# A change to a kernel

A Trainium2 kernel in raw Bass. Each change is traced through the code before it is run; then its result is given, and at the end why.

## The inputs

From the reference program:

~~~python
D_MODEL = 1024
BATCH = 1
SEQ = 128
DEPTH = 2
DEC_BATCH = 1
DEC_SEQ = 512
PAST_LEN = 256
GRID_W = 64
Q_BLOCK = 128
ROPE_THETA = 10000.0
EPS = 1e-6
N_MOD = 6
HEAD_DIM = 64
MIX_W = D_MODEL
MLA_HEADS = 6
MLA_NOPE = 32
MLA_ROPE = 32
MLA_V = 64
KV_RANK = 128
GQA_HEADS = 6
GQA_KV_HEADS = 2
GQA_GROUP = GQA_HEADS // GQA_KV_HEADS
DIFF_HEADS = 4
DIFF_QK = 32
DIFF_V = 64
MLA_W = MLA_HEADS * MLA_V
GQA_W = GQA_HEADS * HEAD_DIM
DIFF_W = DIFF_HEADS * DIFF_V
IN_SIZES = (MLA_HEADS * (MLA_NOPE + MLA_ROPE), KV_RANK, MLA_ROPE,
            GQA_HEADS * HEAD_DIM, GQA_KV_HEADS * HEAD_DIM, GQA_KV_HEADS * HEAD_DIM,
            DIFF_HEADS * 2 * DIFF_QK, DIFF_HEADS * 2 * DIFF_QK, DIFF_HEADS * DIFF_V)
IN_COLS = sum(IN_SIZES)
N_GROUPS = 4
EXPERTS_PER_GROUP = 4
N_EXPERTS = N_GROUPS * EXPERTS_PER_GROUP
TOP_K = 2
D_FF_EXPERT = 256
kernel_name = 'hybrid_diffusion_prefix_trunk_step'
~~~

The reference program's inputs, by name, type and shape:

~~~text
x_prompt: float32 [1, 128, 1024]
x_sample: float32 [1, 512, 1024]
c: float32 [1, 1024]
cache_mla_ckv: float32 [1, 2, 256, 128]
cache_mla_krope: float32 [1, 2, 256, 32]
cache_gqa_k: float32 [1, 2, 256, 2, 64]
cache_gqa_v: float32 [1, 2, 256, 2, 64]
cache_diff_k: float32 [1, 2, 256, 4, 2, 32]
cache_diff_v: float32 [1, 2, 256, 4, 64]
c_ctx: float32 [1024]
norm1_g: float32 [2, 1024]
norm2_g: float32 [2, 1024]
w_mod: float32 [2, 1024, 6144]
b_mod: float32 [2, 6144]
w_in: float32 [2, 1024, 1952]
mla_kv_norm_g: float32 [2, 128]
mla_w_uk: float32 [2, 128, 6, 32]
mla_w_uv: float32 [2, 128, 6, 64]
gqa_q_norm_g: float32 [2, 64]
gqa_k_norm_g: float32 [2, 64]
diff_lambda: float32 [2, 4, 32]
diff_norm_g: float32 [2, 64]
w_out: float32 [2, 1024, 1024]
moe_w_group: float32 [2, 1024, 4]
moe_b_group: float32 [2, 4]
moe_w_router: float32 [2, 1024, 16]
moe_b_router: float32 [2, 16]
moe_w_gate: float32 [2, 16, 1024, 256]
moe_w_up: float32 [2, 16, 1024, 256]
moe_w_down: float32 [2, 16, 256, 1024]
final_norm_g: float32 [1024]
~~~

## The kernel

This version passes the check below. Parts that the changes do not touch are left out, as marked.

~~~python
from contextlib import ExitStack, nullcontext
import numpy as np
import concourse.bass as bass
from concourse import mybir
F32 = mybir.dt.float32
I32 = mybir.dt.int32
ALU = mybir.AluOpType
ACT = mybir.ActivationFunctionType
AX = mybir.AxisListType
P = 128
D = 1024
KC = D // P
DEPTH = 2
T_CTX, T_LAT, PAST = 128, 512, 256
NT = (T_CTX + T_LAT) // P
# ... lines 16 to 20 left out
FF = 256
NE, NGRP, EPG = 16, 4, 4
BLK = [(0, 512), (512, 928), (928, 1440), (1440, 1952)]
N_PAIR = 2 * NT * P
N_ET = (N_PAIR + NE * (P - 1)) // P
N_SLOT = N_ET * P
MIN_ET = -(-N_PAIR // P)
# ... lines 28 to 42 left out
    if h < HM:
        return h * 64
    if h < HM + HG:
        j, g = divmod(h - HM, GKV)
        return 384 + (g * GJ + j) * 64
    return 768 + ((h - HM - HG) // 2) * 64
MAPS_OF_BLOCK = [[h for h in range(N_UNIT) if score_map(h)[0] == b] for b in range(8)]
WO_COLS = [(0, 384), (384, 768), (768, 1024)]
RING = 4
N_MOD = 12
MOD_MID = 6
def ring_uses():
    uses = [("mod", 0, j) for j in range(N_MOD)]
    for l in range(DEPTH):
        uses += [("in", l, b) for b in range(len(BLK))]
        uses += [("out", l, b) for b in range(len(WO_COLS))]
        if l + 1 < DEPTH:
            uses += [("mod", l + 1, j) for j in range(MOD_MID)]
        uses += [("moe", l, i) for i in range(N_ET)]
        if l + 1 < DEPTH:
            uses += [("mod", l + 1, j) for j in range(MOD_MID, N_MOD)]
# ... lines 64 to 71 stand in the diff
    mod_rows = scratch("mod_rows", (DEPTH, 2, 6 * D))
    h_rows = scratch("h_rows", (NT * P, D))
    slot_token = scratch("slot_token", (N_SLOT, 1), I32)
    y_rows = scratch("y_rows", (N_SLOT, D))
    ctx = ExitStack()
    with ctx:
        def sb(name, cols, dt=F32):
            return ctx.enter_context(nc.sbuf_tensor(name, [P, cols], dt))
        def sem(name):
            return ctx.enter_context(nc.semaphore(name))
        x = sb("x", NT * D)
        hT_region = sb("hT_region", KC * NT * P)
        ring = sb("ring", RING * 4096)
        arena = sb("arena", 6 * KEYS + NU * 768 + NT * D)
        qz = sb("qz", 12 * P)
        work = sb("work", 3072)
        k_tok = sb("k_tok", 2 * 640)
        ckvT = sb("ckvT", P)
        ident = sb("ident", P)
        ones = sb("ones", P)
        tri = sb("tri", P)
# ... lines 93 to 121 left out
        ps = ctx.enter_context(nc.psum_tensor("ps", [P, 8, 512], F32))
        x_t = [x[:, t * D:(t + 1) * D] for t in range(NT)]
        hT = hT_region[:].rearrange("p (c n) -> p c n", c=KC)
        slot = [ring[:, s * 4096:(s + 1) * 4096] for s in range(RING)]
# ... lines 126 to 136 left out
        y_out = [arena[:, 13312 + 1024 * s:13312 + 1024 * (s + 1)] for s in range(2)]
        hg = [hT_region[:, 1024 * s:1024 * (s + 1)] for s in range(2)]
        hgT = [hT_region[:, 2048 + 1024 * s:2048 + 1024 * (s + 1)].rearrange("p (c n) -> p c n", c=KC)
# ... lines 140 to 151 left out
        sig = [work[:, 256 * s:256 * (s + 1)] for s in range(2)]
        hid = [work[:, 512 + 256 * s:512 + 256 * (s + 1)] for s in range(2)]
        hidT = [work[:, 1024 + 256 * s:1024 + 256 * (s + 1)].rearrange("p (c n) -> p c n", c=2)
                for s in range(2)]
        pair_q = [[qz[:, (2 * s + i) * P:(2 * s + i + 1) * P] for i in range(2)] for s in range(2)]
        quad_q = [[qz[:, (4 + 4 * s + i) * P:(5 + 4 * s + i) * P] for i in range(4)] for s in range(2)]
        ss1, rs1 = small[:, 0:5], small[:, 5:10]
        ss9, rs9 = small[:, 10:19], small[:, 20:29]
        inv9 = small[:, 30:39]
        mx = small[:, 40:42]
        negm = small[:, 42:44]
        sums = small[:, 44:84]
        rec = small[:, 84:86]
        lam4 = small[:, 86:90]
        lam = small[:, 90:91]
        ss4, rs4 = small[:, 92:96], small[:, 96:100]
        dsc = small[:, 100:101]
        ss2, rs2 = small[:, 104:109], small[:, 109:114]
        ssf, rsf = small[:, 114:119], small[:, 119:124]
        k_view = [k_tok[:, 640 * s:640 * (s + 1)] for s in range(2)]
        def mod_row(j):
            q, k = divmod(j % 8, 2)
            return modrow[32 * q:32 * q + 2, k * 512:(k + 1) * 512]
# ... lines 175 to 181 stand in the diff
        s_modbias = sem("s_modbias")
        s_rowout = [sem(f"s_rowout{s}") for s in range(3)]
        s_modcol = sem("s_modcol")
        s_ctxout = sem("s_ctxout")
        s_gate1 = sem("s_gate1")
        s_bcast = sem("s_bcast")
        s_hout = sem("s_hout")
        s_scatter = sem("s_scatter")
        s_idx = sem("s_idx")
        s_hg = [[sem(f"s_hg{l}_{s}") for s in range(2)] for l in range(DEPTH)]
        s_yout = [[sem(f"s_yout{l}_{s}") for s in range(2)] for l in range(DEPTH)]
        s_yin = [sem(f"s_yin{s}") for s in range(2)]
        s_fill = sem("s_fill")
        s_final = sem("s_final")
        c_const = sem("c_const")
        c_cond = sem("c_cond")
        c_e = sem("c_e")
        x_ready = sem("x_ready")
        mod_done = sem("mod_done")
        mod_evac = sem("mod_evac")
# ... lines 202 to 207 left out
        z_done = sem("z_done")
# ... lines 209 to 230 left out
        lam_e = sem("lam_e")
        ss4_ready = sem("ss4_ready")
        rs4_ready = sem("rs4_ready")
        o_ready = sem("o_ready")
        oT_done = sem("oT_done")
        oT_evac_d = sem("oT_evac_d")
        oT_evac_a = sem("oT_evac_a")
        wo_done = sem("wo_done")
        xo_done = sem("xo_done")
        ss2_ready = sem("ss2_ready")
        rs2_ready = sem("rs2_ready")
        h2_ready = sem("h2_ready")
        h2T_done = sem("h2T_done")
        h2T_evac_d = sem("h2T_evac_d")
        h2T_evac_a = sem("h2T_evac_a")
        rt_done = sem("rt_done")
        lg_ready = sem("lg_ready")
        r_sub = sem("r_sub")
        r_exp = sem("r_exp")
        r_mask = sem("r_mask")
# ... lines 251 to 267 stand in the diff
        N_Q = NT * 8
        N_S = NT * N_UNIT
        N_S5 = (NT - 1) * N_UNIT
        block = ctx.enter_context(nc.Block())
        def row_b(v, n, parts=P):
            return v.unsqueeze(0).to_broadcast([parts, n])
        def key_norm_rows(pool, l, t, rsqrt):
            pool.wait_ge(ss9_ready, l * NT + t + 1)
            rsqrt(rs9, ss9, 9).then_inc(rs9_ready, 1)
            if t == 0:
                pool.wait_ge(k_ready, l * NT + 1)
                pool.wait_ge(z_used_a, l * 3 * NT + 3)
                kb = k_view[0]
                for dst, src in (
                        (o["new_mla_ckv"][0, l], kb[:, 0:128]),
                        (o["new_mla_krope"][0, l], kb[:, 160:192]),
                        (o["new_gqa_k"][0, l].rearrange("s g n -> s (g n)"), kb[:, 256:384]),
                        (o["new_diff_k"][0, l].rearrange("s h k n -> s (h k n)"), kb[:, 384:640]),
                        (o["new_gqa_v"][0, l].rearrange("s g n -> s (g n)"), V[:, 2, 384:512]),
                        (o["new_diff_v"][0, l].rearrange("s h n -> s (h n)"), V[:, 2, 512:768])):
# ... lines 288 to 297 stand in the diff
        tiles_used = {}
        def load_tiles_used(eng, l):
            eng.wait_ge(experts_ready, l + 1)
# ... lines 301 to 312 stand in the diff
            RT[0] += n
            return v
        def v3(v, n):
            return v.rearrange("p (t n) -> p t n", n=n)
        def v4(v):
            return v.rearrange("p (t g e) -> p t g e", t=NT, g=NGRP)
        r_gm, r_gs, r_gex, r_gtop = rt(5), rt(20), rt(20), rt(5)
        r_t1, r_t2, r_t3, r_og = rt(20), rt(20), rt(5), rt(20)
        r_sel, r_es, r_m1, r_m2, r_o1, r_o2 = rt(80), rt(20), rt(5), rt(5), rt(20), rt(20)
        r_es2, r_d, r_ex2, r_den = rt(20), rt(5), rt(5), rt(5)
        r_O1, r_O2, r_M = rt(80), rt(80), rt(80)
        r_cn, r_rank, r_big, r_add = rt(80), rt(80), rt(400), rt(80)
        r_c, r_nt, r_incl, r_excl = rt(16), rt(16), rt(16), rt(16)
        r_sl, r_ex = rt(10), rt(N_ET)
# ... lines 327 to 365 stand in the diff
                             a[name][l].rearrange("(p c) n -> p c n", c=KC)[:, :, c0:c1]
                             ).then_inc(w_landed[g % RING], 16)
        @block.gpsimd
        def _(pool):
            dma = pool.dma_start
            dma(x_t[0], a["x_prompt"][0]).then_inc(s_setup_dma, 16)
            dma(x[:, D:].rearrange("p (t n) -> p t n", t=NT - 1),
                a["x_sample"][0].rearrange("(t p) n -> p t n", p=P)).then_inc(s_setup_dma, 16)
            for l in range(DEPTH):
                for k in range(2):
                    dma(mod_rows[l, k], a["b_mod"][l]).then_inc(s_modbias, 16)
            dma(rope[:].rearrange("p (t n) -> p t n", t=NT),
                a["rope_table"].rearrange("(t p) n -> p t n", p=P)).then_inc(s_setup_dma, 16)
            for v in (ident[:], wuk[:], qz[:], k_tok[:], idx[:]):
                pool.memset(v, 0.0 if v is not None and v.dtype == F32 else 0)
            pool.memset(tri[:], 1.0)
            pool.memset(ones[:], 1.0)
            pool.memset(le[:], 1.0)
            pool.memset(lt[:], 1.0)
            pool.memset(negh[:], -0.5)
# ... lines 386 to 405 left out
            pool.sem_inc(c_const, 1)
# ... lines 407 to 410 left out
            def mod_store(l, j):
                pool.wait_ge(mod_evac, l * N_MOD + j + 1)
# ... lines 413 to 423 left out
            for l in range(DEPTH):
# ... lines 425 to 457 left out
                if l == 0:
                    for j in range(N_MOD):
# ... lines 460 to 468 left out
                if l == 0:
                    dma(y_rows[MIN_ET * P:, :].rearrange("(i p) n -> p i n", p=P),
                        x_t[0].unsqueeze(1).to_broadcast([P, N_ET - MIN_ET, D])).then_inc(s_fill, 16)
# ... lines 472 to 487 left out
                dma(gain_b, row_b(a["norm2_g"][l], D)).then_inc(s_bcast, 16)
                for t in range(NT):
                    pool.wait_ge(ss2_ready, l * NT + t + 1)
                    rsqrt(rs2[:, t:t + 1], ss2[:, t:t + 1], 1).then_inc(rs2_ready, 1)
                    pool.wait_ge(h2_ready, l * NT + t + 1)
                    dma(h_rows[t * P:(t + 1) * P, :], h2).then_inc(s_hout, 16)
                if l + 1 < DEPTH:
                    mod_store(l + 1, 0)
                pool.wait_ge(slots_ready, l + 1)
                for k in range(2):
                    for t in range(NT):
                        c = k * NT + t
                        pool.indirect_dma_start(
                            out=slot_token, out_offset=bass.IndirectOffsetOnAxis(ap=slots_i[:, c:c + 1], axis=0),
                            in_=tok_id[:, t:t + 1], in_offset=None).then_inc(s_scatter, 16)
                pool.wait_ge(s_scatter, l * 160 + 160)
                dma(idx[:], slot_token.rearrange("(i p) one -> p (i one)", p=P), allow_slow_non_contiguous=True).then_inc(s_idx, 16)
                pool.wait_ge(s_idx, l * 16 + 16)
                pool.wait_ge(s_hout, l * 80 + 80)
                if l == 0:
# ... lines 508 to 522 stand in the diff
                            in_offset=bass.IndirectOffsetOnAxis(ap=idx[:, i:i + 1], axis=0)
                        ).then_inc(s_hg[l][i % 2], 16)
                    if i >= 2:
                        y_store(i - 2)
                    if i == 1 and l + 1 < DEPTH:
                        for j in range(1, MOD_MID):
                            mod_store(l + 1, j)
                        mod_columns(l + 1)
                y_store(N_ET - 2)
                y_store(N_ET - 1)
# ... lines 533 to 539 stand in the diff
                    for k in range(2):
                        pool.indirect_dma_start(
                            out=y_in[t % 2][k], out_offset=None, in_=y_rows,
                            in_offset=bass.IndirectOffsetOnAxis(ap=slots_i[:, k * NT + t:k * NT + t + 1], axis=0)
                        ).then_inc(s_yin[t % 2], 16)
                if l + 1 < DEPTH:
                    for j in range(MOD_MID, N_MOD):
                        mod_store(l + 1, j)
            dma(gain_b, row_b(a["final_norm_g"], D)).then_inc(s_final, 16)
            for t in range(NT):
                pool.wait_ge(f_ss, t + 1)
                rsqrt(rsf[:, t:t + 1], ssf[:, t:t + 1], 1).then_inc(f_rs, 1)
            for t in range(NT):
                pool.wait_ge(f_out, t + 1)
                dst = o["y_prompt"][0] if t == 0 else o["y_sample"][0, (t - 1) * P:t * P, :]
                dma(dst, x_t[t]).then_inc(s_final, 16)
            pool.wait_ge(s_final, 16 * (NT + 1))
            pool.wait_ge(s_ctxout, DEPTH * 96)
        @block.scalar
        def _(act):
            for k, src in enumerate((a["c_ctx"], a["c"][0])):
# ... lines 561 to 563 left out
            def mod_copy(l, j):
                act.wait_ge(mod_done, l * N_MOD + j + 1)
                if j >= 8:
                    act.wait_ge(s_rowout[0], 64 * (l + 1))
                elif l >= 1:
                    act.wait_ge(s_rowout[j // 4], 64 * l)
                    act.wait_ge(s_rowout[2], 64 * l)
                act.activation(mod_row(j), ps[0:2, 2 + j % 2, :], ACT.Copy).then_inc(mod_evac, 1)
            for j in range(N_MOD):
                mod_copy(0, j)
            for l in range(DEPTH):
# ... lines 575 to 580 left out
                def hT_copy(t):
                    act.wait_ge(hT_done, l * 2 * NT + 2 * t + 2)
                    act.wait_ge(a1_ready, l + 1)
                    for q in range(4):
                        c = 4 + q
                        k = min(t, 1)
                        last = act.activation(hT[:, c, t * P:(t + 1) * P], ps[:, 7, q * P:(q + 1) * P],
                                              ACT.Identity, bias=mod_c[:, 0, k, c:c + 1],
                                              scale=mod_c[:, 1, k, c:c + 1])
                    last.then_inc(hT_evac, 1)
                def z_copies(t):
                    act.wait_ge(z_used_d, l * 4 * NT + 4 * t + 1)
                    act.activation(q_tok[t][:, 0:384].rearrange("p (h n) -> p h n", h=HM)[:, :, 0:32],
                                   ps[:, 0, 0:384].rearrange("p (h n) -> p h n", h=HM)[:, :, 0:32],
                                   ACT.Copy).then_inc(z_used_a, 1)
                    act.wait_ge(z_used_d, l * 4 * NT + 4 * t + 3)
                    act.activation(V[:, 2 + t, 384:512], ps[:, 2, 128:256], ACT.Copy).then_inc(z_used_a, 1)
                    act.wait_ge(z_used_d, l * 4 * NT + 4 * t + 4)
                    act.activation(V[:, 2 + t, 512:768], ps[:, 3, 256:512], ACT.Copy).then_inc(z_used_a, 1)
                def key_copies_a(u):
                    act.wait_ge(k1_done, l * NU + u + 1)
                    act.wait_ge(k2_done, l * NU + u + 1)
                    act.activation(ckvT[:], ps[:, 4, 0:128], ACT.Copy)
                    act.activation(kT[:, 3:6, KCOL[u]:KCOL[u] + P],
                                   ps[:, 4, 128:512].rearrange("p (j n) -> p j n", j=3),
                                   ACT.Copy).then_inc(kA_evac, 1)
                def key_copies_b(u):
                    act.wait_ge(k2_done, l * NU + u + 2)
                    act.activation(kT[:, 0:3, KCOL[u]:KCOL[u] + P],
                                   ps[:, 5, 0:384].rearrange("p (j n) -> p j n", j=3), ACT.Copy)
                    act.activation(V[:, u, 0:384], ps[:, 6, 0:384], ACT.Copy).then_inc(kB_evac, 1)
# ... lines 612 to 632 left out
                def query_copies(gb):
# ... lines 634 to 636 left out
                    if b < 6:
                        act.activation(pair_q[b % 2][1][64:128, :], src[64:128, :], ACT.Copy).then_inc(qz_a, 1)
                    else:
                        act.activation(quad_q[b % 2][2][64:96, :], src[64:96, :], ACT.Copy)
                        act.activation(quad_q[b % 2][3][96:128, :], src[96:128, :], ACT.Copy).then_inc(qz_a, 1)
# ... lines 642 to 657 left out
                def probsT(n):
# ... lines 659 to 662 left out
                    act.activation(prT[n % 2][:, 384:768], ps[:, 5, 0:384], ACT.Copy).then_inc(pt5_evac, 1)
# ... lines 664 to 677 left out
                def oT_copy(t):
                    act.wait_ge(oT_done, l * 2 * NT + 2 * t + 2)
                    act.activation(hT[:, 4:8, t * P:(t + 1) * P],
                                   ps[:, 5, :].rearrange("p (c n) -> p c n", c=4), ACT.Copy).then_inc(oT_evac_a, 1)
# ... lines 682 to 688 left out
                def h2T_copy(t):
                    act.wait_ge(h2T_done, l * 2 * NT + 2 * t + 2)
                    if t >= 1:
                        act.wait_ge(rt_done, l * NT + t)
                    act.activation(h2T[:, 4:8, :], ps[:, 7, :].rearrange("p (c n) -> p c n", c=4),
                                   ACT.Copy).then_inc(h2T_evac_a, 1)
                oT_copy(0)
                for t in range(NT):
                    if t + 1 < NT:
                        oT_copy(t + 1)
                    norm2_sums(t)
                    h2T_copy(t)
                act.wait_ge(r_sub, 2 * l + 1)
                act.activation(r_gex, r_gs, ACT.Exp).then_inc(r_exp, 1)
                act.wait_ge(r_sub, 2 * l + 2)
                act.activation(r_ex2, r_d, ACT.Exp).then_inc(r_exp, 1)
                if l + 1 < DEPTH:
                    for j in range(MOD_MID):
                        mod_copy(l + 1, j)
                load_tiles_used(act, l)
# ... lines 709 to 725 stand in the diff
                    for j in range(MOD_MID, N_MOD):
                        mod_copy(l + 1, j)
            for t in range(NT):
                act.wait_ge(x_ready, DEPTH * NT + t + 1)
                act.activation(work[:, 1024 * (t % 2):1024 * (t % 2 + 1)], x_t[t], ACT.Square, scale=D ** -0.5,
                               accum_out=ssf[:, t:t + 1]).then_inc(f_ss, 1)
                act.drain()
        @block.vector
        def _(dve):
            tt, ts, stt, cp = dve.tensor_tensor, dve.tensor_scalar, dve.scalar_tensor_tensor, dve.tensor_copy
            red = dve.tensor_reduce
            dve.wait_ge(c_e, 1)
            ts(cond_e[:], cond_e[:], 1.0, None, ALU.add)
            dve.drain()
            dve.reciprocal(cond_e[:], cond_e[:])
            dve.drain()
            tt(silu_c[:], cond[:], cond_e[:], ALU.mult).then_inc(c_cond, 1)
            dve.wait_ge(c_const, 1)
            dve.wait_ge(s_setup_dma, 64)
            dve.sem_inc(x_ready, NT)
            dve.sem_inc(o_evac, 1)
            for l in range(DEPTH):
                dve.wait_ge(s_modcol, l * 32 + 32)
                dve.wait_ge(s_small, (l + 1) * (16 * N_SMALL_IN))
                for k in range(2):
                    last = stt(mod_c[:, 1, k, :], mod_c[:, 1, k, :], 1.0, n1col[:], ALU.add, ALU.mult)
                last.then_inc(a1_ready, 1)
# ... lines 753 to 755 left out
                def hT_copy(t):
                    dve.wait_ge(hT_done, l * 2 * NT + 2 * t + 1)
                    for c in range(4):
                        k = min(t, 1)
                        last = ts(hT[:, c, t * P:(t + 1) * P], ps[:, 7, c * P:(c + 1) * P],
                                  mod_c[:, 1, k, c:c + 1], mod_c[:, 0, k, c:c + 1], ALU.mult, ALU.add)
                    last.then_inc(hT_evac, 1)
                def rotate(t, src, H, w, outs):
# ... lines 764 to 766 left out
                    C = rope_c[:, 0:n].rearrange("p (h k w) -> p h k w", h=H, k=2)
                    S = rope_s[:, 0:n].rearrange("p (h k w) -> p h k w", h=H, k=2)
# ... lines 769 to 772 left out
                    for o_ in outs:
                        tt(o_[:, :, 0:w], C[:, :, 0, :], S[:, :, 1, :], ALU.subtract)
                        last = tt(o_[:, :, w:2 * w], S[:, :, 0, :], C[:, :, 1, :], ALU.add)
                    dve.drain()
                    return last
                def z_block(t, b):
                    dve.wait_ge(z_done, l * 4 * NT + 4 * t + b + 1)
# ... lines 780 to 782 left out
                    if b == 0:
# ... lines 784 to 789 left out
                        cp(junk[:, 0:128], z[:, 384:512])
# ... lines 791 to 795 left out
                    elif b == 1:
# ... lines 797 to 799 left out
                        cp(junk, qv)
# ... lines 801 to 813 left out
                    elif b == 2:
                        kv = z[:, 0:128]
                        cp(junk[:, 0:128], kv)
# ... lines 817 to 829 left out
                    else:
# ... lines 831 to 840 left out
                        dve.sem_inc(k_ready, 1)
# ... lines 842 to 863 left out
                def query_copies(gb):
# ... lines 865 to 867 left out
                    if b < 6:
                        cp(pair_q[b % 2][0][0:64, :], src[0:64, :]).then_inc(qz_d, 1)
                    else:
                        cp(quad_q[b % 2][0][0:32, :], src[0:32, :])
                        cp(quad_q[b % 2][1][32:64, :], src[32:64, :]).then_inc(qz_d, 1)
# ... lines 873 to 885 left out
                def probsT(n):
# ... lines 887 to 890 left out
                    cp(prT[n % 2][:, 0:w], ps[:, 4, 0:w]).then_inc(pt4_evac, 1)
# ... lines 892 to 945 left out
                def oT_copy(t):
                    dve.wait_ge(oT_done, l * 2 * NT + 2 * t + 1)
                    cp(hT[:, 0:4, t * P:(t + 1) * P],
                       ps[:, 4, :].rearrange("p (c n) -> p c n", c=4)).then_inc(oT_evac_d, 1)
                def x_add(t, b):
# ... lines 951 to 955 left out
                    dve.wait_ge(wo_done, l * 15 + n + 1)
# ... lines 957 to 971 left out
                def h2T_copy(t):
# ... lines 973 to 975 left out
                    cp(h2T[:, 0:4, :], ps[:, 6, :].rearrange("p (c n) -> p c n", c=4)).then_inc(h2T_evac_d, 1)
# ... lines 977 to 1040 left out
                cp(r_cn, ps[:, 6, 128:208])
                cp(r_rank, ps[:, 6, 256:336])
# ... lines 1043 to 1060 left out
                dve.drain()
                red(r_incl, b5, AX.X, ALU.add)
                dve.drain()
                b6 = r_big[0:1, 0:N_ET * NE].rearrange("p (i e) -> p i e", e=NE)
                tt(b6, r_incl[0:1, :].unsqueeze(1).to_broadcast([1, N_ET, NE]),
                   iota_t[0:1, :].unsqueeze(2).to_broadcast([1, N_ET, NE]), ALU.is_le)
                tt(r_excl, r_incl, r_nt, ALU.subtract)
                dve.drain()
                red(r_ex[0:1, :], b6, AX.X, ALU.add)
                stt(v3(r_rank, NE), r_excl.unsqueeze(1).to_broadcast([P, NT, NE]), float(P), v3(r_rank, NE),
                    ALU.mult, ALU.add)
                dve.drain()
                cp(experts_i[0:1, N_ET:N_ET + 1], r_incl[0:1, NE - 1:NE])
                dve.drain()
                ts(experts_i[0:1, 0:N_ET], r_ex[0:1, :], float(NE - 1), None, ALU.min).then_inc(experts_ready, 1)
                tt(r_O1, r_O1, r_rank, ALU.mult)
                tt(r_O2, r_O2, r_rank, ALU.mult)
                dve.drain()
                red(r_sl[:, 0:NT], v3(r_O1, NE), AX.X, ALU.add)
                red(r_sl[:, NT:2 * NT], v3(r_O2, NE), AX.X, ALU.add)
                dve.drain()
# ... lines 1082 to 1096 stand in the diff
                        dve.drain()
# ... lines 1098 to 1119 stand in the diff
                    if i >= 1:
                        hiddenT(i - 1)
                    if i < N_ET:
                        hidden(i)
                    if i >= 1:
                        y_copy(i - 1)
                    if i + 1 < N_ET:
                        rows_in(i + 1)
                for t in range(NT):
                    n = (3, 2)[t % 2]
                    dve.wait_ge(s_yin[t % 2], l * (32 * n) + 32 * (t // 2 + 1))
                    y1, y2 = y_in[t % 2]
                    ts(y1, y1, rout_w[:, t:t + 1], None, ALU.mult)
                    dve.drain()
                    stt(y1, y2, rout_w[:, NT + t:NT + t + 1], y1, ALU.mult, ALU.add)
                    dve.drain()
                    tt(y1, y1, gate2b[:, min(t, 1), :], ALU.mult)
                    dve.drain()
                    tt(x_t[t], x_t[t], y1, ALU.add).then_inc(x_ready, 1)
                    dve.drain()
            dve.wait_ge(s_final, 16)
# ... lines 1141 to 1144 left out
        def _(pe):
# ... lines 1146 to 1148 left out
            pe.sem_inc(k2_done, 1)
            pe.sem_inc(hT_evac, 1)
            pe.sem_inc(kA_evac, 1)
            pe.sem_inc(kB_evac, 1)
            pe.wait_ge(c_cond, 1)
            def mod_chunk(l, j):
                g = USE_AT["mod", l, j]
                pe.wait_ge(w_landed[g % RING], USE_CUM[g])
                if l * N_MOD + j >= 1:
                    pe.wait_ge(mod_evac, max(l * N_MOD + j - 1, 1))
                w = slot[g % RING].rearrange("p (c n) -> p c n", c=KC)
                for c in range(KC):
                    last = mm(ps[0:2, 2 + j % 2, :], silu_v[:, :, c], w[:, c, :],
                              start=(c == 0), stop=(c == KC - 1))
                last.then_inc(mod_done, 1)
            for j in range(N_MOD):
                mod_chunk(0, j)
            pe.wait_ge(c_const, 1)
            for l in range(DEPTH):
                w_slots = {}
                def landed(kind, i):
                    g = USE_AT[kind, l, i]
                    pe.wait_ge(w_landed[g % RING], USE_CUM[g])
                    return slot[g % RING]
                def hT_round(t, r):
                    pe.wait_ge(xn_ready, l * NT + t + 1)
                    pe.wait_ge(hT_evac, l * 2 * NT + 2 * t + r + 1)
                    for q in range(4):
                        last = tr(ps[:, 7, q * P:(q + 1) * P], xn[t % 2][:, 4 * r + q:D:KC])
                    last.then_inc(hT_done, 1)
                def z_block(t, b):
                    if t == 0:
                        w_slots["in", b] = landed("in", b)
                        if b == 0:
                            pe.wait_ge(mod_evac, (l + 1) * N_MOD)
# ... lines 1184 to 1191 left out
                    for c in range(KC):
                        last = mm(ps[:, b, 0:n], hT[:, c, t * P:(t + 1) * P], w[:, c, :],
                                  start=(c == 0), stop=(c == KC - 1))
                    last.then_inc(z_done, 1)
# ... lines 1196 to 1245 left out
                def scores(n):
                    t, h = divmod(n, N_UNIT)
                    b, part, plane, _, _ = score_map(h)
# ... lines 1249 to 1262 left out
                def probsT(n):
# ... lines 1264 to 1271 left out
                    for c in range(3):
                        last = tr(ps[:, 4, c * P:(c + 1) * P], pr[n % 2][:, c * P:(c + 1) * P])
                    last.then_inc(pt4_done, 1)
                    if n > N_UNIT:
                        pe.wait_ge(pt5_evac, l * N_S5 + n - N_UNIT)
                    for c in range(3):
                        last = tr(ps[:, 5, c * P:(c + 1) * P], pr[n % 2][:, (3 + c) * P:(4 + c) * P])
                    last.then_inc(pt5_done, 1)
                def values(n):
# ... lines 1281 to 1287 left out
                    for c, u in enumerate(units):
                        last = mm(ps[:, 6, (n % 2) * 64:(n % 2 + 1) * 64], prT[n % 2][:, c * P:(c + 1) * P],
                                  V[:, u, vc:vc + 64], start=(c == 0), stop=(c == len(units) - 1))
                    last.then_inc(pv_done, 1)
# ... lines 1292 to 1306 left out
                def oT_round(t, r):
# ... lines 1308 to 1313 left out
                    for q in range(4):
                        last = tr(ps[:, 4 + r, q * P:(q + 1) * P], q_tok[t][:, 4 * r + q:D:KC])
                    last.then_inc(oT_done, 1)
                def out_block(t, b):
                    n = 3 * t + b
                    if t == 0:
                        w_slots["out", b] = landed("out", b)
# ... lines 1321 to 1328 left out
                    for c in range(KC):
                        last = mm(ps[:, n % 4, 0:w_], hT[:, c, t * P:(t + 1) * P], w[:, c, :],
                                  start=(c == 0), stop=(c == KC - 1))
                    last.then_inc(wo_done, 1)
                def h2T_rounds(t):
# ... lines 1334 to 1341 left out
                    for r in range(2):
                        for q in range(4):
                            last = tr(ps[:, 6 + r, q * P:(q + 1) * P], h2[:, 4 * r + q:D:KC])
                        last.then_inc(h2T_done, 1)
                def router(t):
# ... lines 1347 to 1349 left out
                    for c in range(KC):
                        last = mm(ps[:, 6, 0:20], h2T[:, c, :], w[:, c, :], start=(c == 0), stop=(c == KC - 1))
                    last.then_inc(rt_done, 1)
# ... lines 1353 to 1356 left out
                    if t + 1 < NT:
                        oT_round(t + 1, 0)
                    if t >= 1:
                        h2T_rounds(t - 1)
                    out_block(t, 1)
                    if t + 1 < NT:
                        oT_round(t + 1, 1)
                    if t >= 1:
                        router(t - 1)
                    out_block(t, 2)
                h2T_rounds(NT - 1)
                router(NT - 1)
                pe.wait_ge(xo_done, l * 15 + 15)
                if l + 1 < DEPTH:
                    mod_chunk(l + 1, 0)
                pe.wait_ge(r_mask, l + 1)
                pe.wait_ge(lg_ready, l * NT + NT)
                mm(ps[:, 6, 128:208], ones[:], r_M, start=True, stop=True)
                mm(ps[:, 6, 256:336], tri[:], r_M, start=True, stop=True).then_inc(r_count, 1)
                def rows_T(i):
# ... lines 1377 to 1428 stand in the diff
                load_tiles_used(pe, l)
                rows_T(0)
                for i in range(N_ET + 1):
                    if i >= 1:
                        hidden_T(i - 1)
                    if i < N_ET:
                        gate_up(i)
                    if i >= 1:
                        down(i - 1)
                    if i + 1 < N_ET:
                        rows_T(i + 1)
                if l + 1 < DEPTH:
                    for j in range(MOD_MID, N_MOD):
                        mod_chunk(l + 1, j)
_INS = ['x_prompt', 'x_sample', 'c', 'cache_mla_ckv', 'cache_mla_krope', 'cache_gqa_k', 'cache_gqa_v',
        'cache_diff_k', 'cache_diff_v', 'c_ctx', 'norm1_g', 'norm2_g', 'w_mod', 'b_mod', 'w_in',
        'mla_kv_norm_g', 'mla_w_uk', 'mla_w_uv', 'gqa_q_norm_g', 'gqa_k_norm_g', 'diff_lambda', 'diff_norm_g',
        'w_out', 'moe_w_group', 'moe_b_group', 'moe_w_router', 'moe_b_router', 'moe_w_gate', 'moe_w_up',
        'moe_w_down', 'final_norm_g']
_OUTS = [('y_prompt', (1, T_CTX, D)), ('y_sample', (1, T_LAT, D)),
         ('new_mla_ckv', (1, DEPTH, T_CTX, RANK)), ('new_mla_krope', (1, DEPTH, T_CTX, 32)),
         ('new_gqa_k', (1, DEPTH, T_CTX, GKV, 64)), ('new_gqa_v', (1, DEPTH, T_CTX, GKV, 64)),
         ('new_diff_k', (1, DEPTH, T_CTX, HD, 2, 32)), ('new_diff_v', (1, DEPTH, T_CTX, HD, 64))]
# ... lines 1452 to 1464 left out
def _layer_consts():
    out = np.zeros((DEPTH, 8), np.float32)
    for i in range(DEPTH):
# ... lines 1468 to 1470 left out
def kernel(**inputs):
# ... lines 1472 to 1485 left out
    return tuple(r.results[0][f"out_{name}"] for name, _ in _OUTS)
~~~

## The check

Each version is built for the chip and then run in the instruction-level simulator with its race detector on. The run must end, and the outputs must be finite and agree with the reference within bounds. A version can fail by a data race, a semaphore race, a deadlock, NaN or inf, wrong values, a read of memory that it has not written, or a refusal by the build. The simulator fills memory that was never written with NaN and refuses most reads of bytes that still belong to an earlier tile.

## Change 1, to the kernel above

~~~diff
--- before.py
+++ after.py
@@ -64,8 +64,7 @@
     return uses
 USES = ring_uses()
 USE_AT = {u: g for g, u in enumerate(USES)}
-USE_INC = [32 if u[0] == "moe" else 16 for u in USES]
-USE_CUM = [sum(USE_INC[g % RING:g + 1:RING]) for g in range(len(USES))]
+USE_CUM = [16 * sum(u[0] != "moe" for u in USES[g % RING:g + 1:RING]) for g in range(len(USES))]
 def trunk(nc, a, o):
     def scratch(name, shape, dt=F32):
         return nc.dram_tensor(name, shape, dt).ap()
@@ -175,7 +174,8 @@
         mod_c = modcol[:].rearrange("p (j k c) -> p j k c", j=2, k=2)
         silu_v = silu_c[:].rearrange("p (k c) -> p k c", k=2)
         w_landed = [sem(f"w_landed{s}") for s in range(RING)]
-        wd_landed = [sem(f"wd_landed{s}") for s in range(2)]
+        wgu_landed = [[sem(f"wgu_landed{l}_{s}") for s in range(RING)] for l in range(DEPTH)]
+        wd_landed = [[sem(f"wd_landed{l}_{s}") for s in range(2)] for l in range(DEPTH)]
         s_setup_dma = sem("s_setup_dma")
         s_small = sem("s_small")
         s_cond = sem("s_cond")
@@ -251,17 +251,17 @@
         r_count = sem("r_count")
         slots_ready = sem("slots_ready")
         experts_ready = sem("experts_ready")
-        gt_done = sem("gt_done")
-        gt_evac_d = sem("gt_evac_d")
-        gt_evac_a = sem("gt_evac_a")
-        gu_done = sem("gu_done")
-        sig_done = sem("sig_done")
-        hid_ready = sem("hid_ready")
-        ht_done = sem("ht_done")
-        ht_evac = sem("ht_evac")
-        dn_done = sem("dn_done")
-        y_evac_d = sem("y_evac_d")
-        y_evac_a = sem("y_evac_a")
+        gt_done = [sem(f"gt_done{l}") for l in range(DEPTH)]
+        gt_evac_d = [sem(f"gt_evac_d{l}") for l in range(DEPTH)]
+        gt_evac_a = [sem(f"gt_evac_a{l}") for l in range(DEPTH)]
+        gu_done = [sem(f"gu_done{l}") for l in range(DEPTH)]
+        sig_done = [sem(f"sig_done{l}") for l in range(DEPTH)]
+        hid_ready = [sem(f"hid_ready{l}") for l in range(DEPTH)]
+        ht_done = [sem(f"ht_done{l}") for l in range(DEPTH)]
+        ht_evac = [sem(f"ht_evac{l}") for l in range(DEPTH)]
+        dn_done = [sem(f"dn_done{l}") for l in range(DEPTH)]
+        y_evac_d = [sem(f"y_evac_d{l}") for l in range(DEPTH)]
+        y_evac_a = [sem(f"y_evac_a{l}") for l in range(DEPTH)]
         f_ss = sem("f_ss")
         f_rs = sem("f_rs")
         f_out = sem("f_out")
@@ -288,10 +288,9 @@
                     pool.dma_start(dst, src).then_inc(s_ctxout, 16)
         def y_copy_a(act, l, i):
             with if_used(act, i):
-                act.wait_ge(dn_done, l * N_ET + i + 1)
+                act.wait_ge(dn_done[l], i + 1)
                 y_buffer_free(act, l, i)
-                act.activation(y_out[i % 2][:, 512:1024], ps[:, 6, :], ACT.Copy).then_inc(y_evac_a, 1)
-            else_count(act, i, (y_evac_a, 1))
+                act.activation(y_out[i % 2][:, 512:1024], ps[:, 6, :], ACT.Copy).then_inc(y_evac_a[l], 1)
         def y_buffer_free(eng, l, i):
             if i >= 2:
                 eng.wait_ge(s_yout[l][i % 2], 16 * (i // 2))
@@ -301,12 +300,6 @@
             tiles_used[eng] = eng.value_load(experts_i[0:1, N_ET:N_ET + 1], min_val=MIN_ET, max_val=N_ET)
         def if_used(eng, i):
             return eng.If(tiles_used[eng] > i) if i >= MIN_ET else nullcontext()
-        def else_count(eng, i, *signals):
-            if i >= MIN_ET:
-                with eng.Else():
-                    eng.drain()
-                    for signal, by in signals:
-                        eng.sem_inc(signal, by)
         RT = [0]
         def rt(n, base=work):
             v = base[:, RT[0]:RT[0] + n]
@@ -327,39 +320,44 @@
         assert RT[0] <= 2048
         @block.sync
         def _(sp):
+            def slot_free(g):
+                uk, ul, ui = USES[g - RING]
+                if uk == "mod":
+                    sp.wait_ge(mod_done, ul * N_MOD + ui + 1)
+                elif uk == "in":
+                    sp.wait_ge(z_done, ul * 4 * NT + 4 * (NT - 1) + ui + 1)
+                elif uk == "out":
+                    sp.wait_ge(wo_done, ul * 15 + 3 * (NT - 1) + ui + 1)
+                elif USES[g][0] == "moe":
+                    sp.wait_ge(gu_done[ul], ui + 1)
+                else:
+                    for tile in range(ui % RING, ui + 1, RING):
+                        if tile >= MIN_ET - RING:
+                            with if_used(sp, tile):
+                                sp.wait_ge(gu_done[ul], tile + 1)
             for g, (kind, l, i) in enumerate(USES):
                 if kind == "moe" and i == 0:
                     load_tiles_used(sp, l)
-                if g >= RING:
-                    uk, ul, ui = USES[g - RING]
-                    if uk == "mod":
-                        sp.wait_ge(mod_done, ul * N_MOD + ui + 1)
-                    elif uk == "in":
-                        sp.wait_ge(z_done, ul * 4 * NT + 4 * (NT - 1) + ui + 1)
-                    elif uk == "out":
-                        sp.wait_ge(wo_done, ul * 15 + 3 * (NT - 1) + ui + 1)
-                    else:
-                        sp.wait_ge(gu_done, ul * N_ET + ui + 1)
                 to = slot[g % RING]
                 if kind == "moe":
-                    wd_free = (dn_done, l * N_ET + i - 1) if i >= 2 else (wo_done, l * 15 + 15)
                     with if_used(sp, i):
                         e = sp.snap(l * NE + sp.value_load(experts_i[0:1, i:i + 1], min_val=0, max_val=NE - 1))
+                        slot_free(g)
                         dst = to.rearrange("p (c k n) -> p c k n", c=KC, k=2)
                         for k, name in enumerate(("moe_w_gate", "moe_w_up")):
                             sp.dma_start(dst[:, :, k, :],
                                          a[name].rearrange("l e (p c) f -> (l e) p c f", c=KC)[e]
-                                         ).then_inc(w_landed[g % RING], 16)
-                        sp.wait_ge(*wd_free)
+                                         ).then_inc(wgu_landed[l][i % RING], 16)
+                        if i >= 2:
+                            sp.wait_ge(dn_done[l], i - 1)
+                        else:
+                            sp.wait_ge(wo_done, l * 15 + 15)
                         sp.dma_start(w_dn[i % 2].rearrange("p (c n) -> p c n", c=2),
                                      a["moe_w_down"].rearrange("l e (p c) n -> (l e) p c n", c=2)[e]
-                                     ).then_inc(wd_landed[i % 2], 16)
-                    if i >= MIN_ET:
-                        with sp.Else():
-                            sp.sem_inc(w_landed[g % RING], 32)
-                            sp.wait_ge(*wd_free)
-                            sp.sem_inc(wd_landed[i % 2], 16)
+                                     ).then_inc(wd_landed[l][i % 2], 16)
                     continue
+                if g >= RING:
+                    slot_free(g)
                 name, (c0, c1) = {"mod": ("w_mod", (i * 512, (i + 1) * 512)), "in": ("w_in", BLK[min(i, 3)]),
                                   "out": ("w_out", WO_COLS[min(i, 2)])}[kind]
                 sp.dma_start(to[:, 0:KC * (c1 - c0)].rearrange("p (c n) -> p c n", c=KC),
@@ -508,15 +506,15 @@
                     pool.wait_ge(s_fill, 16)
                 def y_store(i):
                     with if_used(pool, i):
-                        pool.wait_ge(y_evac_d, l * N_ET + i + 1)
-                        pool.wait_ge(y_evac_a, l * N_ET + i + 1)
+                        pool.wait_ge(y_evac_d[l], i + 1)
+                        pool.wait_ge(y_evac_a[l], i + 1)
                         dma(y_rows[i * P:(i + 1) * P, :], y_out[i % 2]).then_inc(s_yout[l][i % 2], 16)
                 load_tiles_used(pool, l)
                 for i in range(N_ET):
                     if i < 2:
                         pool.wait_ge(wo_done, l * 15 + 15)
                     else:
-                        pool.wait_ge(gt_done, l * N_ET + i - 1)
+                        pool.wait_ge(gt_done[l], i - 1)
                     with if_used(pool, i):
                         pool.indirect_dma_start(
                             out=hg[i % 2], out_offset=None, in_=h_rows,
@@ -533,7 +531,6 @@
                 for i in range(MIN_ET - 2, N_ET):
                     with if_used(pool, i):
                         pool.wait_ge(s_yout[l][i % 2], 16 * (i // 2 + 1))
-                pool.wait_ge(gu_done, l * N_ET + N_ET)
                 for t in range(NT):
                     if t >= 2:
                         pool.wait_ge(x_ready, l * NT + NT + t - 1)
@@ -709,17 +706,16 @@
                 for i in range(N_ET + 1):
                     if i < N_ET:
                         with if_used(act, i):
-                            act.wait_ge(gt_done, l * N_ET + i + 1)
+                            act.wait_ge(gt_done[l], i + 1)
                             if i >= 2:
-                                act.wait_ge(gu_done, l * N_ET + i - 1)
+                                act.wait_ge(gu_done[l], i - 1)
                             act.activation(hgT[i % 2][:, 4:8, :], ps[:, 1, :].rearrange("p (c n) -> p c n", c=4),
-                                           ACT.Copy).then_inc(gt_evac_a, 1)
-                            act.wait_ge(gu_done, l * N_ET + i + 1)
+                                           ACT.Copy).then_inc(gt_evac_a[l], 1)
+                            act.wait_ge(gu_done[l], i + 1)
                             if i >= 2:
-                                act.wait_ge(hid_ready, l * N_ET + i - 1)
+                                act.wait_ge(hid_ready[l], i - 1)
                             act.activation(sig[i % 2], ps[:, 2 + i % 2, 0:FF], ACT.Exp, scale=-1.0
-                                           ).then_inc(sig_done, 1)
-                        else_count(act, i, (gt_evac_a, 1), (sig_done, 1))
+                                           ).then_inc(sig_done[l], 1)
                     if i >= 1:
                         y_copy_a(act, l, i - 1)
                 if l + 1 < DEPTH:
@@ -1082,15 +1078,14 @@
                 cp(slots_i[:], r_sl).then_inc(slots_ready, 1)
                 def rows_in(i):
                     with if_used(dve, i):
-                        dve.wait_ge(gt_done, l * N_ET + i + 1)
+                        dve.wait_ge(gt_done[l], i + 1)
                         if i >= 2:
-                            dve.wait_ge(gu_done, l * N_ET + i - 1)
-                        cp(hgT[i % 2][:, 0:4, :], ps[:, 0, :].rearrange("p (c n) -> p c n", c=4)).then_inc(gt_evac_d, 1)
-                    else_count(dve, i, (gt_evac_d, 1))
+                            dve.wait_ge(gu_done[l], i - 1)
+                        cp(hgT[i % 2][:, 0:4, :], ps[:, 0, :].rearrange("p (c n) -> p c n", c=4)).then_inc(gt_evac_d[l], 1)
                 def hidden(i):
                     with if_used(dve, i):
                         G_ = ps[:, 2 + i % 2, :]
-                        dve.wait_ge(sig_done, l * N_ET + i + 1)
+                        dve.wait_ge(sig_done[l], i + 1)
                         ts(sig[i % 2], sig[i % 2], 1.0, None, ALU.add)
                         dve.drain()
                         dve.reciprocal(sig[i % 2], sig[i % 2])
@@ -1098,22 +1093,19 @@
                         tt(sig[i % 2], sig[i % 2], G_[:, 0:FF], ALU.mult)
                         dve.drain()
                         if i >= 2:
-                            dve.wait_ge(ht_done, l * N_ET + i - 1)
-                        tt(hid[i % 2], sig[i % 2], G_[:, FF:2 * FF], ALU.mult).then_inc(hid_ready, 1)
-                    else_count(dve, i, (hid_ready, 1))
+                            dve.wait_ge(ht_done[l], i - 1)
+                        tt(hid[i % 2], sig[i % 2], G_[:, FF:2 * FF], ALU.mult).then_inc(hid_ready[l], 1)
                 def hiddenT(i):
                     with if_used(dve, i):
-                        dve.wait_ge(ht_done, l * N_ET + i + 1)
+                        dve.wait_ge(ht_done[l], i + 1)
                         if i >= 2:
-                            dve.wait_ge(dn_done, l * N_ET + i - 1)
-                        cp(hidT[i % 2], ps[:, 4, 0:FF].rearrange("p (c n) -> p c n", c=2)).then_inc(ht_evac, 1)
-                    else_count(dve, i, (ht_evac, 1))
+                            dve.wait_ge(dn_done[l], i - 1)
+                        cp(hidT[i % 2], ps[:, 4, 0:FF].rearrange("p (c n) -> p c n", c=2)).then_inc(ht_evac[l], 1)
                 def y_copy(i):
                     with if_used(dve, i):
-                        dve.wait_ge(dn_done, l * N_ET + i + 1)
+                        dve.wait_ge(dn_done[l], i + 1)
                         y_buffer_free(dve, l, i)
-                        cp(y_out[i % 2][:, 0:512], ps[:, 5, :]).then_inc(y_evac_d, 1)
-                    else_count(dve, i, (y_evac_d, 1))
+                        cp(y_out[i % 2][:, 0:512], ps[:, 5, :]).then_inc(y_evac_d[l], 1)
                 load_tiles_used(dve, l)
                 rows_in(0)
                 for i in range(N_ET + 1):
@@ -1377,52 +1369,48 @@
                     with if_used(pe, i):
                         pe.wait_ge(s_hg[l][i % 2], 16 * (i // 2 + 1))
                         if i >= 1:
-                            pe.wait_ge(gt_evac_d, l * N_ET + i)
-                            pe.wait_ge(gt_evac_a, l * N_ET + i)
+                            pe.wait_ge(gt_evac_d[l], i)
+                            pe.wait_ge(gt_evac_a[l], i)
                         else:
                             pe.wait_ge(xo_done, l * 15 + 15)
                         for c in range(KC):
                             last = tr(ps[:, c // 4, (c % 4) * P:(c % 4 + 1) * P], hg[i % 2][:, c:D:KC])
-                        last.then_inc(gt_done, 1)
-                    else_count(pe, i, (gt_done, 1))
+                        last.then_inc(gt_done[l], 1)
                 def gate_up(i):
                     with if_used(pe, i):
-                        w = landed("moe", i).rearrange("p (c n) -> p c n", c=KC)
-                        pe.wait_ge(gt_evac_d, l * N_ET + i + 1)
-                        pe.wait_ge(gt_evac_a, l * N_ET + i + 1)
+                        pe.wait_ge(wgu_landed[l][i % RING], 32 * (i // RING + 1))
+                        w = slot[USE_AT["moe", l, i] % RING].rearrange("p (c n) -> p c n", c=KC)
+                        pe.wait_ge(gt_evac_d[l], i + 1)
+                        pe.wait_ge(gt_evac_a[l], i + 1)
                         if i >= 2:
-                            pe.wait_ge(hid_ready, l * N_ET + i - 1)
+                            pe.wait_ge(hid_ready[l], i - 1)
                         elif l + 1 < DEPTH:
                             pe.wait_ge(mod_evac, (l + 1) * N_MOD + MOD_MID)
                         for c in range(KC):
                             last = mm(ps[:, 2 + i % 2, :], hgT[i % 2][:, c, :], w[:, c, :],
                                       start=(c == 0), stop=(c == KC - 1))
-                        last.then_inc(gu_done, 1)
-                    else_count(pe, i, (gu_done, 1))
+                        last.then_inc(gu_done[l], 1)
                 def hidden_T(i):
                     with if_used(pe, i):
-                        pe.wait_ge(hid_ready, l * N_ET + i + 1)
+                        pe.wait_ge(hid_ready[l], i + 1)
                         if i >= 1:
-                            pe.wait_ge(ht_evac, l * N_ET + i)
+                            pe.wait_ge(ht_evac[l], i)
                         for c in range(2):
                             last = tr(ps[:, 4, c * P:(c + 1) * P], hid[i % 2][:, c:FF:2])
-                        last.then_inc(ht_done, 1)
-                    else_count(pe, i, (ht_done, 1))
+                        last.then_inc(ht_done[l], 1)
                 def down(i):
                     with if_used(pe, i):
-                        n = ((N_ET + 1) // 2, N_ET // 2)[i % 2]
-                        pe.wait_ge(wd_landed[i % 2], l * (16 * n) + 16 * (i // 2 + 1))
-                        pe.wait_ge(ht_evac, l * N_ET + i + 1)
+                        pe.wait_ge(wd_landed[l][i % 2], 16 * (i // 2 + 1))
+                        pe.wait_ge(ht_evac[l], i + 1)
                         if i >= 1:
-                            pe.wait_ge(y_evac_d, l * N_ET + i)
-                            pe.wait_ge(y_evac_a, l * N_ET + i)
+                            pe.wait_ge(y_evac_d[l], i)
+                            pe.wait_ge(y_evac_a[l], i)
                         w = w_dn[i % 2].rearrange("p (c n) -> p c n", c=2)
                         for k in range(2):
                             for c in range(2):
                                 last = mm(ps[:, 5 + k, :], hidT[i % 2][:, c, :], w[:, c, k * 512:(k + 1) * 512],
                                           start=(c == 0), stop=(c == 1))
-                        last.then_inc(dn_done, 1)
-                    else_count(pe, i, (dn_done, 1))
+                        last.then_inc(dn_done[l], 1)
                 if l + 1 < DEPTH:
                     for j in range(1, MOD_MID):
                         mod_chunk(l + 1, j)
~~~

### Trace

1. The diff in order.
- `USE_INC` goes; `USE_CUM` counts 16 per non-"moe" use.
- `wgu_landed[l][slot]` is new (8 semaphores); `wd_landed` becomes per layer (4).
- `gt_done` through `y_evac_a` become one semaphore per layer, 11 more in all.
- `y_copy_a` loses its `else_count`, and `else_count` is deleted.
- SP: `slot_free(g)`; for "moe" it is called inside `if_used`; gate/up loads increment `wgu_landed`; the Else branch goes.
- Pool: `y_store` and the gather loop use `[l]`; the wait `gu_done >= l*N_ET+N_ET` goes.
- ACT, DVE and PE: thresholds lose `l * N_ET`, all `else_count` calls go, `gate_up` waits on `wgu_landed`, and `down` on `wd_landed[l]`.

2. Constants. `N_PAIR` = 2·5·128 = 1280. `N_ET` = (1280 + 16·127)//128 = 3312//128 = 25. `MIN_ET` = 10. Tiles 0 to 9 are unconditional; tiles 10 to 24 run under `eng.If(tiles_used[eng] > i)`. Let U be the number of used tiles, 10 to 25.

3. Ring landings. Do the split counts still match? In a slot, `w_landed` gets 16 per mod/in/out use, which is what `USE_CUM` sums. The tiles of one layer are consecutive in `USES`, so slot g % 4 and index i % 4 pair one to one. Tile 0 waits `wgu_landed[l][0]` >= 32, tile 4 waits 64, tile 24 waits 32·7 = 224. Tile 4's loads follow `gu_done[l] >= 1`, which follows tile 0's full 32. Since tile 4's loads must not help to meet the wait for tile 0's 32, this matters, and the wait `sp.wait_ge(gu_done[ul], ui + 1)` closes it.

4. Slot reuse at the edges. For layer 0 the four uses before tile 0 are mod(1,2) to mod(1,5), waited through `mod_done`; for layer 1 they are in 3 and out 0 to 2. A used tile i implies that i-4 is used, so the unconditional wait there can be met. After layer 0, mod(1,6) to mod(1,9) replace tiles 21 to 24. For `ui` = 21 the loop runs 1, 5, 9, 13, 17, 21 and keeps those >= 6. With U = 16 it waits tile 9 (10) and tile 13 (14) and skips 17 and 21. The slot's last reader, tile 13, is covered. mod(1,10) and mod(1,11) wait on mod uses. SP closes.

5. Down weights. Tile i waits `dn_done[l] >= i - 1`, that is down(i-2). Tile 24 in slot 0 waits for 16·13 = 208 on `wd_landed[l][0]`. Tiles 0 and 1 wait `wo_done`, l·15+15, as before. The layer 1 loads of tiles 0 and 1 come after all of layer 0, since `wo_done` for layer 1 depends on x from layer 0. Fine.

6. The consumers inside conditionals. `rows_T(i)` waits `gt_evac_d[l] >= i`; `gate_up` waits `hid_ready[l] >= i-1`; `down` waits `y_evac_d[l] >= i`; each names a tile not later than i, and all sit inside `if_used(pe, i)`. ACT's waits in its loop and DVE's in `rows_in`, `hidden`, `hiddenT` and `y_copy` are inside their conditionals too. For i = U-1 the thresholds are at most U, and each counter ends at U. These can be met.

7. Pool's `y_store(i)` waits `y_evac_d[l]` and `y_evac_a[l]` inside `if_used(pool, i)`: fine. The gather loop is different:
`if i < 2: pool.wait_ge(wo_done, ...)`
`else: pool.wait_ge(gt_done[l], i - 1)`
`with if_used(pool, i):`
The wait on `gt_done[l]` stands before the conditional. Is it reached for unused tiles? The Python `for i in range(N_ET)` emits it for every i from 2 to 24, without a runtime test.

8. Who increments `gt_done[l]`? Only `last.then_inc(gt_done[l], 1)` in `rows_T`, inside `if_used(pe, i)`. The removed `else_count(pe, i, (gt_done, 1))` had supplied the count of each skipped tile. Now the counter ends at U. Trip i = 2 asks 1; trip 12 asks 11; trip 24 asks 23. With U = 16, trip 17 asks 16 and is met, and its `y_store(15)` is issued. Trip 18 asks 17, which never comes. In general Pool sticks at i = U + 2 whenever U + 2 <= 24, so for every U <= 22.

9. Can U be 23 or more with these inputs? U is the sum of ceil(n_e / 128) over 16 experts with the n_e summing to 1280, a mean of 80. U = 23 needs 23·128 - 1280 = 1664 empty rows, 104 for each of 16 experts on average. An expert of about 80 rows leaves 48 empty, and one at 150 leaves 106. That would need most experts either nearly empty or just above 128 or 256. Ordinary routing gives roughly 16 to 20. The input generator is not printed, but such an extreme is improbable.

10. Does something else release Pool? `gt_done[l]` is per layer, so layer 1's transposes cannot feed layer 0's counter. Pool never reaches the y_in gathers, `s_yin` stays at 0, and DVE stops at `dve.wait_ge(s_yin[t % 2], ...)`. `x_ready` never rises, and layer 1 cannot start.

11. The removed `gu_done` wait before the y_in gathers. The y_in placement is left out. The waits on `s_yout` for tiles 8 up to the last used one imply that every gate_up and down is complete, through `dn_done` and the evacuations. If y_in shares ring or hidden buffers, the used tiles' readers are finished. SP's mod loads into the ring are a matter that the omitted lines decide.

12. Builder questions. Semaphores grow by 8 + 2 + 11 = 21. The Trainium skill gives 256 per core; the printed declarations with the omitted lines come to well under that, though the exact sum cannot be formed. No compute operand, shape or memory changes. Before Pool sticks, the layer 0 tile pipeline keeps its ordering waits for used tiles, so no earlier race shows.

13. Weighing. The Pool wait outside the conditional can be met only when U >= 23; for any other routing it holds for ever in layer 0. The forecast is a hang on Pool at gather trip U + 2, with DVE then waiting on `s_yin`. The remaining places give no failure that would be met before it.

Verdict before the run: it deadlocks (chance of passing: 4 in 100).

### Result

The version deadlocked.

~~~text
DeadlockException: Deadlock detected!
simulate(): machine quiescent with 10 timeline(s) still parked — deadlock:
  The program has branches, so an instruction said to be still to come may never run.
  Core 0: PL is stuck at I-1785 (CompareAndBranch, just before kernel.py:519): gt_done0 (Sem200) is 20 and must be >= 21. PE I-14620 (Matmult, kernel.py:1140) would have added 1, but PE has gone past it and it hasn't run.
  Core 0: SP is stuck at I-714 (DMACopy, kernel.py:363): z_done (Sem154) is 20 and must be >= 37. PE I-14995 (Matmult, kernel.py:1185) would add 1, but comes 44 instructions after I-14944, where PE is stuck; 19 more instructions would add to it.
  Core 0: PE is stuck at I-14944 (EventSemaphore, just before kernel.py:1140): xn_ready (Sem151) is 5 and must be >= 6. DVE I-7916 (TensorScalarPtr, kernel.py:751) would add 1, but comes 43 instructions after I-7867, where DVE is stuck; 4 more instructions would add to it.
  Core 0: ACT is stuck at I-3885 (Activation, kernel.py:576): x_ready (Sem145) is 5 and must be >= 6. DVE I-7873 (TensorTensor, kernel.py:1130) would add 1, but comes 6 instructions after I-7867, where DVE is stuck; 9 more instructions would add to it.
  Core 0: DVE is stuck at I-7867 (TensorScalarPtr, kernel.py:1124): s_yin0 (Sem138) is 0 and must be >= 32. PL I-1921 (DMACopy, kernel.py:538) would add 16, b
~~~

## Trying a fix

Steps 7 and 8 found it. Pool's `gt_done0` stands at 20 and must reach 21, so U is 20 and trip 22 is stuck. The repair makes `gt_done[l]`'s wait conditional; no other printed per-tile wait stands outside `if_used`. The message's DVE line is cut.

~~~diff
--- before.py
+++ after.py
@@ -514,7 +514,7 @@
                     if i < 2:
                         pool.wait_ge(wo_done, l * 15 + 15)
-                    else:
-                        pool.wait_ge(gt_done[l], i - 1)
                     with if_used(pool, i):
+                        if i >= 2:
+                            pool.wait_ge(gt_done[l], i - 1)
                         pool.indirect_dma_start(
                             out=hg[i % 2], out_offset=None, in_=h_rows,
~~~

A used tile i implies that tile i - 2 was transposed, so the wait for i - 1 can be met, and unused trips skip it. Gathers of used tiles keep their guard on `hg`. The new risk lies behind the hang: the y_in gathers now run without the removed `gu_done` wait, and layer 1 runs for the first time. The `y_evac` waits in `y_store` follow every used `gate_up`, so a pass is expected. Chance of passing: 88 in 100.

The patched version passed the check.

The run confirms the cure for these inputs: both layers finish, so the `y_in` gathers also pass without the `gu_done` wait that the change removed. Other counts of used tiles were not tried, and the patched version was not run on a chip. The patch adds no order and gives up nothing of the change: a gather for a used tile keeps its wait, and a skipped trip asks nothing. The run shows no other place that needs mending.

## Why change 1 failed

The rule comes from the code and the message: a wait on every path needs its increments on every path. The starting kernel had the same unconditional wait, but `else_count(pe, i, (gt_done, 1))` made up the count of each skipped tile. The Trainium skill's page on debugging hangs lists unsatisfiable semaphore waits as a cause, so a chip would hang on such routing (not run).

The trace in hindsight. The forecast was right, by the true cause: steps 7, 8 and 10 are the deciding ones, and they hold. Step 9 rested on a guess about routing, since the input generator is not printed, and 20 used tiles lie at the top of its range. Step 12 guessed the semaphore total; the build accepted it. Step 11 left its doubt to omitted lines; the patched version also lacks that `gu_done` wait and passed, which settles it for the simulator and these inputs alone.

To carry over. When the compensating increments of skipped branches are removed from a kernel with runtime conditionals, check on every engine that each wait on those semaphores is reached only where the increments it counts also run, and run the loop with far fewer tiles used than the maximum: here 23 or more used tiles of 25 would not have shown the fault.
